# A change to a kernel

A Trainium2 kernel in Tile for eight cores. Each change is traced through the code before it is run; then its result is given, and at the end why.

## The reference

~~~python
import math
import jax, jax.numpy as jnp
from jax import lax
import numpy as np
D_MODEL = 1024
BATCH = 1
SEQ = 4096
DEPTH = 1
D_MIX = D_MODEL
D_POOL = D_MIX // 2
D_CONV = D_MIX - D_POOL
POOL_WINDOWS = (2, 4, 8, 16)
N_POOL_GROUPS = len(POOL_WINDOWS)
POOL_GROUP_W = D_POOL // N_POOL_GROUPS
CONV_WIDTH = 31
N_CONV_GROUPS = 8
LN_EPS = 1e-5
DEEPNORM_ALPHA = (2.0 * DEPTH) ** 0.25
DEEPNORM_BETA = (8.0 * DEPTH) ** -0.25
IN_SPLITS = (D_POOL, D_POOL, 2 * D_CONV, D_CONV)
D_IN = sum(IN_SPLITS)
kernel_name = "hybrid_pool_conformer_conv_adaln_deepnorm"
def layer_norm(x, eps=LN_EPS):
    x32 = x.astype(jnp.float32)
    mu = jnp.mean(x32, axis=-1, keepdims=True)
    var = jnp.mean(jnp.square(x32 - mu), axis=-1, keepdims=True)
    return ((x32 - mu) * lax.rsqrt(var + eps)).astype(x.dtype)
def causal_multiscale_pool(u):
    b, s, _ = u.shape
    ug = u.reshape(b, s, N_POOL_GROUPS, POOL_GROUP_W).astype(jnp.float32)
    cs = jnp.cumsum(ug, axis=1)
    t = jnp.arange(1, s + 1, dtype=jnp.float32)
    outs = []
    for g, w in enumerate(POOL_WINDOWS):
        cg = cs[:, :, g]
        lagged = jnp.pad(cg[:, :-w], ((0, 0), (w, 0), (0, 0)))
        count = jnp.minimum(t, float(w))[:, None]
        outs.append((cg - lagged) / count)
    pooled = jnp.stack(outs, axis=2)
    return (pooled - ug).astype(u.dtype)
def causal_depthwise_conv(v, w_dw, b_dw):
    y = lax.conv_general_dilated(
        v, w_dw,
        window_strides=(1,),
        padding=[(CONV_WIDTH - 1, 0)],
        dimension_numbers=("NWC", "WIO", "NWC"),
        feature_group_count=v.shape[-1],
    )
    return y + b_dw
def setup_float32(seed: int = 0) -> dict:
    key = jax.random.key(0)
    ks = jax.random.split(key, 20)
    f32 = jnp.float32
    nrm = lambda k, shape, s: (jax.random.normal(k, shape, f32) * s)
    inputs = {
        "x": nrm(ks[0], (BATCH, SEQ, D_MODEL), 1.0),
        "c": nrm(ks[1], (BATCH, D_MODEL), 1.0),
        "w_ada": nrm(ks[2], (D_MODEL, 3 * D_MODEL), 0.5 * D_MODEL ** -0.5),
        "b_ada": nrm(ks[3], (3 * D_MODEL,), 0.01),
        "w_in": nrm(ks[4], (D_MODEL, D_IN), D_MODEL ** -0.5),
        "b_in": nrm(ks[5], (D_IN,), 0.01),
        "w_pool": nrm(ks[6], (N_POOL_GROUPS, POOL_GROUP_W, POOL_GROUP_W), DEEPNORM_BETA * POOL_GROUP_W ** -0.5),
        "b_pool": nrm(ks[7], (N_POOL_GROUPS, POOL_GROUP_W), 0.01),
        "ls_pool": 1.0 + nrm(ks[8], (D_POOL,), 0.02),
        "w_dw": nrm(ks[9], (CONV_WIDTH, 1, D_CONV), CONV_WIDTH ** -0.5),
        "b_dw": nrm(ks[10], (D_CONV,), 0.01),
        "ln_conv_g": 1.0 + nrm(ks[11], (D_CONV,), 0.02),
        "ln_conv_b": nrm(ks[12], (D_CONV,), 0.01),
        "w_pw": nrm(ks[13], (D_CONV, D_CONV), DEEPNORM_BETA * D_CONV ** -0.5),
        "b_pw": nrm(ks[14], (D_CONV,), 0.01),
        "w_out": nrm(ks[15], (D_MIX, D_MODEL), DEEPNORM_BETA * D_MIX ** -0.5),
        "b_out": nrm(ks[16], (D_MODEL,), 0.01),
        "ln_post_g": 1.0 + nrm(ks[17], (D_MODEL,), 0.02),
        "ln_post_b": nrm(ks[18], (D_MODEL,), 0.01),
    }
    return inputs
def reference_float32(x, c, w_ada, b_ada, w_in, b_in, w_pool, b_pool, ls_pool, w_dw, b_dw,
              ln_conv_g, ln_conv_b, w_pw, b_pw, w_out, b_out, ln_post_g, ln_post_b):
    for _ in range(DEPTH):
        mod = jax.nn.silu(c) @ w_ada + b_ada
        shift, scale, gate = jnp.split(mod, 3, axis=-1)
        h = layer_norm(x) * (1.0 + scale[:, None, :]) + shift[:, None, :]
        proj = h @ w_in + b_in
        o1 = IN_SPLITS[0]
        o2 = o1 + IN_SPLITS[1]
        o3 = o2 + IN_SPLITS[2]
        u_a, z_a, glu_b, z_b = proj[..., :o1], proj[..., o1:o2], proj[..., o2:o3], proj[..., o3:]
        pooled = causal_multiscale_pool(u_a)
        y_a = jnp.einsum("bsgc,gcd->bsgd", pooled, w_pool) + b_pool
        y_a = y_a.reshape(y_a.shape[0], y_a.shape[1], D_POOL) * ls_pool * jax.nn.silu(z_a)
        v = glu_b[..., :D_CONV] * jax.nn.sigmoid(glu_b[..., D_CONV:])
        v = causal_depthwise_conv(v, w_dw, b_dw)
        v = jax.nn.silu(layer_norm(v) * ln_conv_g + ln_conv_b)
        y_b = (v @ w_pw + b_pw) * jax.nn.silu(z_b)
        y = jnp.concatenate([y_a, y_b], axis=-1) @ w_out + b_out
        x = layer_norm(DEEPNORM_ALPHA * x + gate[:, None, :] * y) * ln_post_g + ln_post_b
    return x
_first_inputs = setup_float32
def setup_float32(seed=0):
    import zlib
    import numpy as np
    out = dict(_first_inputs(seed))
    spreads = {}
    factors = {'b_ada': 8.0,
     'b_in': 8.0,
     'b_pool': 8.0,
     'ls_pool': 8.0,
     'b_dw': 8.0,
     'ln_conv_g': 8.0,
     'ln_conv_b': 8.0,
     'b_pw': 8.0,
     'b_out': 8.0,
     'ln_post_g': 2.875,
     'ln_post_b': 5.805}
    for name, (base, spread) in spreads.items():
        noise = np.random.default_rng([zlib.crc32(name.encode()), seed]).standard_normal(out[name].shape)
        drawn = base * np.exp(spread * noise) if base else spread * noise
        out[name] = __import__('jax').numpy.asarray(drawn.astype(out[name].dtype))
    for name, factor in factors.items():
        out[name] = (out[name] * factor).astype(out[name].dtype)
    return out
_narrow_inputs = setup_float32
def setup_float32(seed=0):
    out = dict(_narrow_inputs(seed))
    wider = {'ls_pool': 10.66,
     'ln_conv_g': 12.0,
     'ln_conv_b': 12.0,
     'b_pw': 12.0,
     'b_out': 3.46,
     'ln_post_g': 3.25,
     'ln_post_b': 3.23}
    for name, times in wider.items():
        mean = out[name].mean()
        out[name] = (mean + times * (out[name] - mean)).astype(out[name].dtype)
    return out
_drawn_inputs = setup_float32
def setup_float32(seed=0):
    import zlib
    import numpy as np
    out = dict(_drawn_inputs(seed))
    spreads = {}
    factors = {}
    for name, (base, spread) in spreads.items():
        noise = np.random.default_rng([zlib.crc32(name.encode()), seed]).standard_normal(out[name].shape)
        drawn = base * np.exp(spread * noise) if base else spread * noise
        out[name] = __import__('jax').numpy.asarray(drawn.astype(out[name].dtype))
    for name, factor in factors.items():
        out[name] = (out[name] * factor).astype(out[name].dtype)
    return out
def setup_inputs():
    return {k: jnp.asarray(v).astype(jnp.bfloat16) for k, v in setup_float32(0).items()}
def reference(**inputs):
    out = reference_float32(**{k: v.astype(jnp.float32) for k, v in inputs.items()})
    return jax.tree.map(lambda v: v.astype(jnp.bfloat16), out)
~~~

## The kernel

This version passes the check below.

~~~python
import numpy as np
import concourse.bass as bass
import concourse.tile as tile
from concourse import mybir
from concourse.libnrt import ArmIdentity, get_dma_mask_from_physical
F32 = mybir.dt.float32
BF16 = mybir.dt.bfloat16
ACTF = mybir.ActivationFunctionType
OP = mybir.AluOpType
ET = mybir.EngineType
D = 1024
T = 512
HALO = 32
EPS = 1e-5
ALPHA = 2.0 ** 0.25
GROUPS = [list(range(8))]
def input_shard_spec():
    return {
        "w_ada": (None, ("core_a", "core_b", "hbm")),
        "b_ada": (("core_a", "core_b", "hbm"),),
    }
def kernel(tc, ins, outs):
    nc = tc.nc
    out = outs[0]
    x = ins["x"][0]
    with (
        tc.sbuf_pool(name="const", bufs=1) as cp,
        tc.sbuf_pool(name="work", bufs=2) as wp,
        tc.sbuf_pool(name="big", bufs=1) as bp,
        tc.sbuf_pool(name="stack", bufs=2) as stp,
        tc.sbuf_pool(name="small", bufs=4) as sp,
        tc.tile_pool(name="acc", bufs=4, space=bass.MemoryType.PSUM) as pp,
        tc.tile_pool(name="outp", bufs=4, space=bass.MemoryType.PSUM) as op_pool,
    ):
        pid = nc.sync.partition_id()
        with tc.manual_schedule():
            _body(tc, nc, ins, x, out, pid, cp, wp, bp, stp, sp, pp, op_pool)
def _body(tc, nc, ins, x, out, pid, cp, wp, bp, stp, sp, pp, op_pool):
    gath = cp.tile([128, 4, 7, D], BF16, name="gath")
    mall = cp.tile([128, 8, 3], F32, name="mall")
    coll = tc.collective(replica_groups=GROUPS, shared_outs=[mall[:]], sems=1)
    cc = coll.__enter__()
    (recv,) = cc.sems
    crow = gath[0:8, 3, 3, 0:128]
    nc.sync.dma_start(out=crow, in_=ins["c"][0].rearrange("(b q) -> b q", q=128))
    wada = gath[:, 0, 1:4, :].rearrange("p a d -> p (a d)").rearrange("p (k n) -> p k n", k=8)
    nc.scalar.dma_start(out=wada, in_=ins["w_ada"][:, :].rearrange("(k p) n -> p k n", p=128))
    brow = gath[0:3, 3, 3, 128:256]
    nc.scalar.dma_start(out=brow, in_=ins["b_ada"][:].rearrange("(b q) -> b q", q=128))
    xt = []
    for t in range(4):
        xx = cp.tile([128, D], BF16, name=f"x{t}")
        xt.append(xx)
    xh = gath[0:HALO, 0, 6, :]
    nc.sync.dma_start(out=xh, in_=x.rearrange("(r t) d -> r t d", r=8)[bass.ds((pid + 7) % 8, 1), T - HALO : T, :].rearrange("o t d -> (o t) d"))
    for t in range(2):
        nc.sync.dma_start(out=xt[t][:], in_=x[bass.ds(pid * T + t * 128, 128), :])
    tab = np.zeros((8, 1 + 4 * 16), np.float32)
    for r in range(8):
        tab[r, 0] = 0.0 if r == 0 else 1.0
        for g in range(4):
            w = 2 << g
            for t in range(16):
                tab[r, 1 + g * 16 + t] = (1.0 / min(t + 1, w)) if r == 0 else 1.0 / w
    tabd = nc.inline_tensor(tab, name="core_tab")
    ctab = cp.tile([128, 65], F32, name="ctab")
    nc.sync.dma_start(out=ctab[:], in_=tabd[bass.ds(pid, 1), :].rearrange("o n -> (o n)").partition_broadcast(128))
    idb = cp.tile([128, 128], BF16, name="idb")
    nc.gpsimd.memset(idb[:], 0.0)
    nc.gpsimd.affine_select(out=idb[:], in_=idb[:], compare_op=OP.not_equal, fill=1.0, base=0, pattern=[[-1, 128]], channel_multiplier=1)
    wdwr = gath[0:31, 1, 3, 0:512]
    nc.gpsimd.dma_start(out=wdwr, in_=ins["w_dw"][:, 0, :])
    vrow = gath[0:64, 3, 3, 256:384]
    offs = {}
    o = 0
    for nm, n in (("b_in", 20), ("b_dw", 4), ("b_pool", 4), ("ln_conv_g", 4), ("ln_conv_b", 4), ("b_pw", 4), ("ls_pool", 4)):
        src = ins[nm]
        src = src[:, :] if nm == "b_pool" else src[:].rearrange("(b q) -> b q", q=128)
        nc.gpsimd.dma_start(out=vrow[o : o + n, :], in_=src)
        offs[nm] = o
        o += n
    NV = o
    rev = cp.tile([31, 32], BF16, name="rev")
    nc.gpsimd.memset(rev[:], 0.0)
    nc.gpsimd.affine_select(out=rev[:], in_=rev[:], compare_op=OP.not_equal, fill=0.5, base=-30, pattern=[[1, 32]], channel_multiplier=1)
    nhalf = cp.tile([128, 8], F32, name="nhalf")
    nc.vector.memset(nhalf[:], -0.5)
    warm = cp.tile([128, 1], F32, name="warm")
    nc.scalar.activation(out=warm[:], in_=nhalf[:, 0:1], func=ACTF.Silu)
    onesf = cp.tile([128, 128], F32, name="onesf")
    nc.vector.memset(onesf[:], 1.0)
    onecol = cp.tile([128, 1], BF16, name="onecol")
    nc.vector.memset(onecol[:], 1.0 / 512.0)
    mv = cp.tile([128, 5, 2], F32, name="mv")
    nc.vector.memset(mv[:], 1.0)
    idf = cp.tile([128, 128], F32, name="idf")
    nc.vector.tensor_copy(out=idf[:], in_=idb[:])
    i32 = cp.tile([128, 32], BF16, name="i32")
    nc.vector.tensor_add(i32[:], idb[:, 0:32], idb[:, 32:64])
    nc.vector.tensor_add(i32[:], i32[:], idb[:, 64:96])
    nc.vector.tensor_add(i32[:], i32[:], idb[:, 96:128])
    pair = cp.tile([128, 128], F32, name="pair")
    nc.vector.tensor_add(pair[:, 0:64], idf[:, 0:64], idf[:, 64:128])
    nc.vector.tensor_scalar(out=pair[:, 0:64], in0=pair[:, 0:64], scalar1=0.5, scalar2=None, op0=OP.mult)
    nc.vector.tensor_copy(out=pair[:, 64:128], in_=pair[:, 0:64])
    diff = cp.tile([128, 128], F32, name="diff")
    nc.vector.tensor_sub(diff[:], idf[:], pair[:])
    s2 = cp.tile([HALO, 4], F32, name="s2")
    ctp = op_pool.tile([128, 16], BF16, name="ctp", tag="outp")
    nc.tensor.transpose(ctp[:, 0:8], crow, idb[0:8, 0:8])
    csil = cp.tile([128, 8], BF16, name="csil")
    nc.scalar.activation(out=csil[:], in_=ctp[:, 0:8], func=ACTF.Silu)
    mps = op_pool.tile([128, 3], F32, name="mps", tag="outp")
    for j in range(3):
        nc.tensor.matmul(mps[:, j : j + 1], lhsT=brow, rhs=idb[0:3, j : j + 1], start=True, stop=False)
        for k in range(8):
            nc.tensor.matmul(mps[:, j : j + 1], lhsT=wada[:, k, 128 * j : 128 * j + 128], rhs=csil[:, k : k + 1], start=False, stop=(k == 7))
    dump2 = gath[0:HALO, 2, 2, :]
    nc.scalar.activation(out=dump2, in_=xh, func=ACTF.Square, accum_out=s2[:, 1:2])
    mloc = cp.tile([128, 3], F32, name="mloc")
    nc.scalar.copy(out=mloc[:], in_=mps[:])
    stats = cp.tile([128, 5, 2, 6], F32, name="stats")
    rs = cp.tile([128, 5], F32, name="rs")
    ve = cp.tile([128, 5], F32, name="ve")
    xnh = gath[0:HALO, 1, 4, :]
    xn = [gath[:, 0, 0, :], gath[:, 1, 0, :], gath[:, 2, 0, :], gath[:, 3, 0, :]]
    def ln_stats(i):
        src, n = (xh, HALO) if i == 0 else (xt[i - 1][:], 128)
        for h in range(2):
            nc.vector.bn_stats(out=stats[0:n, i, h, :], in_=src[:, 512 * h : 512 * h + 512])
        nc.vector.bn_aggr(out=mv[0:n, i, :], in_=stats[0:n, i, :, :].rearrange("p a b -> p (a b)"))
    def ln_rstd(i0, i1):
        nc.vector.tensor_scalar(out=ve[:, i0:i1], in0=mv[:, i0:i1, 1], scalar1=EPS, scalar2=None, op0=OP.add)
        nc.gpsimd.tensor_tensor(out=rs[:, i0:i1], in0=ve[:, i0:i1], in1=nhalf[:, 0 : i1 - i0], op=OP.pow)
    def ln_norm(i):
        src, y, n = (xh, xnh, HALO) if i == 0 else (xt[i - 1][:], xn[i - 1], 128)
        nc.vector.tensor_scalar(out=y, in0=src, scalar1=mv[0:n, i, 0:1], scalar2=rs[0:n, i : i + 1], op0=OP.subtract, op1=OP.mult)
    inc = cc.remote_dma_broadcast_einops(mall[:], mloc[:], remote_sem=recv, repeat="R p f -> S p R f")
    cc.wait_inc(recv, inc, acquire=[mall[:]])
    coll.__exit__(None, None, None)
    win = cp.tile([128, 8, 2560], BF16, name="win")
    wind = ins["w_in"][:, :].rearrange("(k p) n -> p k n", p=128)
    def load_win(c0, cn):
        return nc.sync.dma_start(out=win[:, :, c0 : c0 + cn], in_=wind[:, :, c0 : c0 + cn])
    first = load_win(1536, 256)
    tc.add_manual_dep(first.ins, cc.last_trigger.ins.name, mybir.DependencyInfo(mybir.DependencyClass.Sync, mybir.DependencyReason.DATA), reason="broadcast before weights")
    load_win(1024, 256)
    load_win(1792, 256)
    load_win(1280, 256)
    for t in range(2, 4):
        nc.sync.dma_start(out=xt[t][:], in_=x[bass.ds(pid * T + t * 128, 128), :])
    load_win(0, 512)
    load_win(512, 512)
    load_win(2048, 512)
    wpool = cp.tile([128, 4, 128], BF16, name="wpool")
    wpw = cp.tile([128, 4, 512], BF16, name="wpw")
    wout = cp.tile([128, 8, D], BF16, name="wout")
    lsb = gath[:, 2, 4, 0:512]
    boutb = gath[:, 2, 3, :]
    bcast = {}
    grow = gath[0:8, 3, 4, 0:256].bitcast(F32)
    gdram = nc.dram_tensor("gate_row", [8, 128], F32)
    gate = gath[:, 1, 1:3, :].rearrange("p a d -> p (a d)").bitcast(F32)
    gbb = gath[:, 3, 1:3, :].rearrange("p a d -> p (a d)").bitcast(F32)
    def load_mid():
        nc.sync.dma_start(out=gdram[:, :], in_=grow)
        nc.sync.dma_start(out=wpool[:], in_=ins["w_pool"][:, :, :].rearrange("g c d -> c g d"))
        nc.sync.dma_start(out=lsb, in_=ins["ls_pool"][:].partition_broadcast(128))
        nc.sync.dma_start(out=boutb, in_=ins["b_out"][:].partition_broadcast(128))
        nc.sync.dma_start(out=wout[:, 0:4, :], in_=ins["w_out"][0:512, :].rearrange("(k p) n -> p k n", p=128))
        nc.sync.dma_start(out=wout[:, 4:8, :], in_=ins["w_out"][512:1024, :].rearrange("(k p) n -> p k n", p=128))
    def load_late():
        nc.sync.dma_start(out=wpw[:], in_=ins["w_pw"][:, :].rearrange("(k p) n -> p k n", p=128))
        for nm in ("ln_post_g", "ln_post_b"):
            bt = cp.tile([128, D], BF16, name=f"bc_{nm}")
            nc.sync.dma_start(out=bt[:], in_=ins[nm][:].partition_broadcast(128))
            bcast[nm] = bt
            bt2 = cp.tile([128, 512], BF16, name=f"bp_{nm}")
            for h in range(2):
                nc.sync.dma_start(out=bt2[64 * h : 64 * h + 64, :], in_=ins[nm][512 * h : 512 * h + 512].partition_broadcast(64))
            bcast[nm + "_packed"] = bt2
    dump = gath[0:HALO, 2, 1, :]
    nc.vector.tensor_scalar(out=dump, in0=xh, scalar1=-1.0 / D, scalar2=0.0, op0=OP.mult, op1=OP.add, accum_out=s2[:, 0:1])
    def bn(i, h):
        nc.vector.bn_stats(out=stats[:, i, h, :], in_=xt[i - 1][:, 512 * h : 512 * h + 512])
    def aggr(i):
        nc.vector.bn_aggr(out=mv[:, i, :], in_=stats[:, i, :, :].rearrange("p a b -> p (a b)"))
    bn(1, 0)
    nc.vector.tensor_mul(s2[:, 2:3], s2[:, 0:1], s2[:, 0:1])
    bn(1, 1)
    nc.vector.scalar_tensor_tensor(out=s2[:, 2:3], in0=s2[:, 1:2], scalar=1.0 / D, in1=s2[:, 2:3], op0=OP.mult, op1=OP.subtract)
    aggr(1)
    bn(2, 0)
    nc.vector.tensor_scalar(out=mv[0:HALO, 0, 1:2], in0=s2[:, 2:3], scalar1=0.0, scalar2=None, op0=OP.max)
    ln_rstd(0, 2)
    bn(2, 1)
    aggr(2)
    ln_rstd(2, 3)
    nc.vector.tensor_mul(s2[:, 3:4], s2[:, 0:1], rs[0:HALO, 0:1])
    nc.scalar.activation(out=xnh, in_=xh, func=ACTF.Identity, scale=rs[0:HALO, 0:1], bias=s2[:, 3:4])
    ln_norm(1)
    ln_norm(2)
    vps = op_pool.tile([128, 64], BF16, name="vps", tag="outp")
    nc.tensor.transpose(vps[:, 0:NV], vrow[0:NV, :], idb[0:NV, 0:NV])
    vcol = cp.tile([128, NV], F32, name="vcol")
    nc.scalar.copy(out=vcol[:, 0:NV], in_=vps[:, 0:NV])
    def vec(nm, b):
        return vcol[:, offs[nm] + b : offs[nm] + b + 1]
    lsp = slice(offs["ls_pool"], offs["ls_pool"] + 4)
    bpl = slice(offs["b_pool"], offs["b_pool"] + 4)
    nc.gpsimd.tensor_tensor(out=vcol[:, bpl], in0=vcol[:, bpl], in1=vcol[:, lsp], op=OP.mult)
    hbias = cp.tile([128, 4], F32, name="hbias")
    nc.scalar.mul(hbias[:], vcol[:, 12:16], 0.5)
    wps = op_pool.tile([128, 512], F32, name="wps", tag="outp")
    for i in range(6):
        nc.tensor.matmul(wps[:], lhsT=idb[:], rhs=xt[0][:, 0:512], start=True, stop=True)
    mflat = mall[:].rearrange("p r f -> p (r f)")
    shift = mflat[:, 0:8]
    scale1 = cp.tile([128, 8], F32, name="scale1")
    nc.vector.tensor_scalar(out=scale1[:], in0=mflat[:, 8:16], scalar1=1.0, scalar2=None, op0=OP.add)
    hT = cp.tile([128, 8, HALO + T], BF16, name="hT")
    u = cp.tile([128, 4, HALO + T], BF16, name="u")
    v = cp.tile([128, 4, HALO + T], BF16, name="v")
    m0 = ctab[:, 0:1]
    CH = [(0, HALO + 256), (HALO + 256, HALO + 512)]
    CL = 256
    S = CL + 28
    def transposes(ci):
        lo, hi = CH[ci]
        n = hi - lo
        for k in range(8):
            pool, tag = (pp, "acc") if k % 2 else (op_pool, "outp")
            tp = pool.tile([128, n], BF16, name="tp", tag=tag)
            f = slice(128 * k, 128 * k + 128)
            q = 0
            if ci == 0:
                nc.tensor.transpose(tp[:, 0:HALO], xnh[:, f], idb[0:HALO, 0:HALO])
                q = HALO
            for t in range(2):
                nc.tensor.transpose(tp[:, q + 128 * t : q + 128 * t + 128], xn[2 * ci + t][:, f], idb[:])
            if k in (1, 4, 6):
                nc.scalar.activation(out=hT[:, k, lo:hi], in_=tp[:], func=ACTF.Identity, scale=scale1[:, k : k + 1], bias=shift[:, k : k + 1])
            else:
                nc.vector.tensor_scalar(out=hT[:, k, lo:hi], in0=tp[:], scalar1=scale1[:, k : k + 1], scalar2=shift[:, k : k + 1], op0=OP.mult, op1=OP.add)
    def project(blk, lo, hi):
        ps = pp.tile([128, hi - lo], F32, name="pj", tag="acc")
        for k in range(8):
            nc.tensor.matmul(ps[:], lhsT=win[:, k, 128 * blk : 128 * blk + 128], rhs=hT[:, k, lo:hi], start=(k == 0), stop=(k == 7))
        return ps
    def glu(ci, b):
        lo, hi = CH[ci]
        n = hi - lo
        pg = project(12 + b, lo, hi)
        th = wp.tile([128, n], F32, name="th")
        nc.scalar.activation(out=th[:], in_=pg[:], func=ACTF.Tanh, scale=0.5, bias=hbias[:, b : b + 1])
        yield
        pa = project(8 + b, lo, hi)
        av = wp.tile([128, n], F32, name="av")
        nc.scalar.activation(out=av[:], in_=pa[:], func=ACTF.Identity, bias=vec("b_in", 8 + b))
        nc.vector.scalar_tensor_tensor(out=v[:, b, lo:hi], in0=th[:], scalar=1.0, in1=av[:], op0=OP.add, op1=OP.mult)
        if ci == 0:
            nc.vector.tensor_scalar(out=v[:, b, 0:HALO], in0=v[:, b, 0:HALO], scalar1=m0, scalar2=None, op0=OP.mult)
        yield
    sts = {}
    def stack(ci):
        a0 = HALO + CL * ci
        st = stp.tile([128, 4, 4, S], BF16, name="st")
        sts[ci] = st
        for j in range(4):
            lo = a0 - 28 - j
            for g in range(4):
                nc.sync.dma_start(out=st[32 * j : 32 * j + 32, :, g, :], in_=v[32 * g : 32 * g + 32, :, lo : lo + S])
    def proj_u(ci):
        lo, hi = CH[ci]
        for b in range(4):
            pu = project(b, lo, hi)
            nc.vector.tensor_scalar(out=u[:, b, lo:hi], in0=pu[:], scalar1=vec("b_in", b), scalar2=None, op0=OP.add)
            yield
        if ci == 0:
            nc.vector.tensor_scalar(out=u[:, :, 0:HALO], in0=u[:, :, 0:HALO], scalar1=m0, scalar2=None, op0=OP.mult)
    pooled = bp.tile([128, 4, CL], BF16, name="pooled")
    sza = bp.tile([128, 4, CL], BF16, name="sza")
    szb = bp.tile([128, 4, CL], BF16, name="szb")
    yT = bp.tile([128, 8, CL], BF16, name="yT")
    def windows(ci):
        a0 = HALO + CL * ci
        e0 = a0 + CL
        cl = CL
        wb = bp.tile([128, 4, 16 + cl], BF16, name="wb")
        L = a0 - 16
        nc.vector.tensor_tensor(out=wb[:], in0=u[:, :, L:e0], in1=u[:, :, L - 1 : e0 - 1], op=OP.add)
        wbn = bp.tile([128, 3, 16 + cl], BF16, name="wbn")
        nc.vector.tensor_tensor(out=wbn[:, 0:3, 2:], in0=wb[:, 1:4, 2:], in1=wb[:, 1:4, : 14 + cl], op=OP.add)
        nc.vector.tensor_tensor(out=wb[:, 2:4, 6:], in0=wbn[:, 1:3, 6:], in1=wbn[:, 1:3, 2 : 12 + cl], op=OP.add)
        nc.vector.tensor_tensor(out=wbn[:, 2:3, 14:], in0=wb[:, 3:4, 14:], in1=wb[:, 3:4, 6 : 8 + cl], op=OP.add)
        return wb, wbn
    def pool_sub(ci, w2):
        wb, wbn = w2
        a0 = HALO + CL * ci
        e0 = a0 + CL
        for g in range(4):
            s, sg = ((wb, 0), (wbn, 0), (wb, 2), (wbn, 2))[g]
            lo = 0
            if ci == 0:
                tmp = sp.tile([128, 16], F32, name="ptmp")
                nc.vector.tensor_mul(tmp[:], s[:, sg, 16:32], ctab[:, 1 + 16 * g : 17 + 16 * g])
                nc.vector.tensor_sub(pooled[:, g, 0:16], tmp[:], u[:, g, a0 : a0 + 16])
                lo = 16
            nc.vector.scalar_tensor_tensor(out=pooled[:, g, lo:], in0=s[:, sg, 16 + lo :], scalar=1.0 / (2 << g), in1=u[:, g, a0 + lo : e0], op0=OP.mult, op1=OP.subtract)
            yield
    def proj_z(ci, blk0, dst, q=0, n=CL):
        a0 = HALO + CL * ci + q
        for b in range(4):
            pz = project(blk0 + b, a0, a0 + n)
            nc.scalar.activation(out=dst[:, b, q : q + n], in_=pz[:], func=ACTF.Silu, bias=vec("b_in", blk0 + b))
            yield
    def pool_mm(q=0, n=CL):
        for g in range(4):
            ps = pp.tile([128, n], F32, name="pm", tag="acc")
            nc.tensor.matmul(ps[:], lhsT=wpool[:, g, :], rhs=pooled[:, g, q : q + n], start=True, stop=True)
            nc.vector.scalar_tensor_tensor(out=yT[:, g, q : q + n], in0=ps[:], scalar=vec("b_pool", g), in1=sza[:, g, q : q + n], op0=OP.add, op1=OP.mult)
    yc = bp.tile([128, 4, CL], BF16, name="yc")
    ysq = bp.tile([128, 4, CL], BF16, name="ysq")
    wc = cp.tile([128, 128, 32], BF16, name="wc")
    def conv(ci, q, n):
        for b in range(4):
            ps = pp.tile([128, n], F32, name="pc", tag="acc")
            for k in range(8):
                for g in range(4):
                    nc.tensor.matmul(ps[32 * g : 32 * g + 32, :], lhsT=wc[:, (4 * b + g) * 8 + k, :], rhs=sts[ci][:, b, g, 28 - 4 * k + q : 28 - 4 * k + q + n], start=(k == 0), stop=(k == 7), tile_position=(0, 32 * g))
            nc.scalar.activation(out=yc[:, b, q : q + n], in_=ps[:], func=ACTF.Identity, bias=vec("b_dw", b))
            nc.vector.tensor_mul(ysq[:, b, q : q + n], yc[:, b, q : q + n], yc[:, b, q : q + n])
    def conv_stats(q, n, dgs):
        nt = n // 128
        sps = pp.tile([128, nt, 2], F32, name="sps", tag="acc")
        for t in range(nt):
            for s, src in enumerate((yc, ysq)):
                for b in range(4):
                    nc.tensor.matmul(sps[:, t, s : s + 1], lhsT=src[:, b, q + 128 * t : q + 128 * t + 128], rhs=onecol[:], start=(b == 0), stop=(b == 3))
        mu = sp.tile([128, nt, 2], F32, name="mu")
        nc.vector.tensor_copy(out=mu[:], in_=sps[:])
        vr = sp.tile([128, nt], F32, name="vr")
        nc.vector.tensor_mul(vr[:], mu[:, :, 0], mu[:, :, 0])
        nc.vector.scalar_tensor_tensor(out=vr[:], in0=mu[:, :, 1], scalar=EPS, in1=vr[:], op0=OP.add, op1=OP.subtract)
        nc.vector.tensor_scalar(out=vr[:], in0=vr[:], scalar1=EPS, scalar2=None, op0=OP.max)
        rsd = sp.tile([128, nt], F32, name="rsd")
        nc.gpsimd.tensor_tensor(out=rsd[:], in0=vr[:], in1=nhalf[:, 0:nt], op=OP.pow)
        yield
        mrs = sp.tile([128, nt], F32, name="mrs")
        nc.vector.tensor_mul(mrs[:], mu[:, :, 0], rsd[:])
        for t in range(nt):
            for s in (rsd, mrs):
                dg = sp.tile([128, 128], F32, name="dg")
                nc.vector.tensor_scalar(out=dg[:], in0=idf[:], scalar1=s[:, t : t + 1], scalar2=None, op0=OP.mult)
                dgs.append(dg)
            yield
    def conv_ln(dgs, q, n):
        rb = pp.tile([128, n], F32, name="rb", tag="acc")
        mb = pp.tile([128, n], F32, name="mb", tag="acc")
        for t in range(n // 128):
            f = slice(128 * t, 128 * t + 128)
            nc.tensor.matmul(rb[:, f], lhsT=onesf[:], rhs=dgs[2 * t][:], start=True, stop=True)
            nc.tensor.matmul(mb[:, f], lhsT=onesf[:], rhs=dgs[2 * t + 1][:], start=True, stop=True)
        nb = 256 // n
        for b in range(0, 4, nb):
            r3 = rb[:].unsqueeze(1).to_broadcast([128, nb, n])
            m3 = mb[:].unsqueeze(1).to_broadcast([128, nb, n])
            t1 = wp.tile([128, nb, n], F32, name="t1", tag="th")
            nc.vector.tensor_mul(t1[:], yc[:, b : b + nb, q : q + n], r3)
            t2 = wp.tile([128, nb, n], F32, name="t2", tag="av")
            nc.vector.tensor_sub(t2[:], t1[:], m3)
            for i in range(nb):
                nc.scalar.activation(out=ysq[:, b + i, q : q + n], in_=t2[:, i, :], func=ACTF.Silu, scale=vec("ln_conv_g", b + i), bias=vec("ln_conv_b", b + i))
    def pointwise(q, n):
        for b in range(4):
            ps = pp.tile([128, n], F32, name="pw", tag="acc")
            for k in range(4):
                nc.tensor.matmul(ps[:], lhsT=wpw[:, k, 128 * b : 128 * b + 128], rhs=ysq[:, k, q : q + n], start=(k == 0), stop=(k == 3))
            nc.vector.scalar_tensor_tensor(out=yT[:, 4 + b, q : q + n], in0=ps[:], scalar=vec("b_pw", b), in1=szb[:, b, q : q + n], op0=OP.add, op1=OP.mult)
    def out_tile(cc, ti):
        q = 128 * (ti % 2)
        zst = sp.tile([128, 2, 6], F32, name="zst")
        zh = []
        for h in range(2):
            f = slice(512 * h, 512 * h + 512)
            zp = op_pool.tile([128, 512], F32, name="zp", tag="outp")
            zh.append(zp)
            nc.tensor.matmul(zp[:], lhsT=idb[:], rhs=xt[ti][:, f], start=True, stop=False)
            for k in range(8):
                nc.tensor.matmul(zp[:], lhsT=yT[:, k, q : q + 128], rhs=wout[:, k, f], start=False, stop=(k == 7))
            nc.vector.bn_stats(out=zst[:, h, :], in_=zp[:])
            yield
        zmv = sp.tile([128, 2], F32, name="zmv")
        nc.vector.bn_aggr(out=zmv[:], in_=zst[:].rearrange("p a b -> p (a b)"))
        zve = sp.tile([128, 1], F32, name="zve")
        nc.vector.tensor_scalar(out=zve[:], in0=zmv[:, 1:2], scalar1=EPS / (ALPHA * ALPHA), scalar2=None, op0=OP.add)
        zrs = sp.tile([128, 1], F32, name="zrs")
        nc.gpsimd.tensor_tensor(out=zrs[:], in0=zve[:], in1=nhalf[:, 0:1], op=OP.pow)
        yield
        znm = sp.tile([128, 1], F32, name="znm")
        nc.vector.scalar_tensor_tensor(out=znm[:], in0=zmv[:, 0:1], scalar=-1.0, in1=zrs[:], op0=OP.mult, op1=OP.mult)
        o1 = wp.tile([128, D], BF16, name="o1")
        for h in range(2):
            f = slice(512 * h, 512 * h + 512)
            nc.scalar.activation(out=o1[:, f], in_=zh[h][:], func=ACTF.Identity, scale=zrs[:], bias=znm[:])
        yield
        nc.vector.tensor_mul(o1[:], o1[:], bcast["ln_post_g"][:])
        nc.vector.tensor_add(o1[:], o1[:], bcast["ln_post_b"][:])
        deliver(cc, ti, o1)
    def out_packed(cc, q):
        zp = op_pool.tile([128, 512], F32, name="zp", tag="outp")
        for k in range(-1, 8):
            for h in range(2):
                f = slice(512 * h, 512 * h + 512)
                if k < 0:
                    lhs, rhs = idb[:, q - 128 : q - 64], xt[3][:, f]
                else:
                    lhs, rhs = yT[:, k, q : q + 64], wout[:, k, f]
                nc.tensor.matmul(zp[64 * h : 64 * h + 64, :], lhsT=lhs, rhs=rhs, start=(k < 0), stop=(k == 7), tile_position=(0, 64 * h))
            if k == 3:
                yield
        zst = sp.tile([128, 6], F32, name="zst")
        nc.vector.bn_stats(out=zst[:], in_=zp[:])
        zmv = sp.tile([128, 2], F32, name="zmv")
        nc.vector.bn_aggr(out=zmv[:], in_=zst[:])
        yield
        sps = pp.tile([128, 4], F32, name="sps", tag="acc")
        nc.tensor.matmul(sps[:, 0:2], lhsT=pair[:], rhs=zmv[:], start=True, stop=True)
        nc.tensor.matmul(sps[:, 2:3], lhsT=diff[:], rhs=zmv[:, 0:1], start=True, stop=True)
        zm = sp.tile([128, 4], F32, name="zm")
        nc.vector.tensor_copy(out=zm[:, 0:3], in_=sps[:, 0:3])
        zve = sp.tile([128, 1], F32, name="zve")
        nc.vector.tensor_mul(zve[:], zm[:, 2:3], zm[:, 2:3])
        nc.vector.scalar_tensor_tensor(out=zve[:], in0=zm[:, 1:2], scalar=EPS / (ALPHA * ALPHA), in1=zve[:], op0=OP.add, op1=OP.add)
        zrs = sp.tile([128, 1], F32, name="zrs")
        nc.gpsimd.tensor_tensor(out=zrs[:], in0=zve[:], in1=nhalf[:, 0:1], op=OP.pow)
        y = wp.tile([128, 512], BF16, name="yz", tag="th")
        nc.vector.scalar_tensor_tensor(out=y[:], in0=zp[:], scalar=zm[:, 0:1], in1=bcast["ln_post_g_packed"][:], op0=OP.subtract, op1=OP.mult)
        yield
        o1 = wp.tile([128, 512], BF16, name="o1")
        nc.vector.scalar_tensor_tensor(out=o1[:], in0=y[:], scalar=zrs[:], in1=bcast["ln_post_b_packed"][:], op0=OP.mult, op1=OP.add)
        deliver(cc, 3 + (q - 128) // 64, o1)
    phys = {}
    for k in range(128):
        a = ArmIdentity(k, n=128)
        phys[a.logical] = a.pa
    total = 0
    for r in range(1, 8):
        total += bin(get_dma_mask_from_physical(phys[r].phys, phys[0].phys)).count("1")
    ov = out[0].rearrange("(r t p) d -> p r t d", r=8, p=128)
    ov2 = out[0].rearrange("(r t p) d -> p r t d", r=8, p=64)
    def deliver(cc, pi, o3):
        sem = cc.sems[pi]
        ti = min(pi, 3)
        f = slice(0, D) if pi < 3 else slice(512 * (pi - 3), 512 * (pi - 3) + 512)
        if pi < 3:
            parts = [(slice(0, 128), ov[:, :, ti, :])]
        else:
            parts = [(slice(64 * h, 64 * h + 64), ov2[:, :, 3 + pi, 512 * h : 512 * h + 512]) for h in range(2)]
        for arm in tc.SwitchCoreId([ET.Pool, ET.SP], n=128):
            rank = arm.logical % 8
            root = phys[arm.logical - rank]
            if rank:
                cc.remote_dma(
                    gath[:, ti, rank - 1, f],
                    o3[:],
                    remote_sem=sem,
                    pid=root.pnc,
                    routing_id=root.rid,
                    dma_engine_mask=get_dma_mask_from_physical(arm.pa.phys, root.phys),
                )
            else:
                for p, dst in parts:
                    nc.sync.dma_start(out=dst[:, 0, :], in_=o3[p, :])
                cc.wait_entry_barrier(synchronizes=[gath[:, ti, :, f]])
                cc.wait_inc(sem, total, acquire=[gath[:, ti, :, f]])
                for p, dst in parts:
                    nc.sync.dma_start(out=dst[:, 1:8, :], in_=gath[p, ti, :, f])
    def chain(*gens):
        for g in gens:
            yield from g
    def run(main, side=(), n=None, every=1):
        side = iter(side)
        for i, _ in enumerate(main):
            if (i + 1) % every == 0:
                next(side, None)
            if n is not None and i + 1 == n:
                return
    def each(*fns):
        for f in fns:
            f()
            yield
    def gate_row():
        gps = op_pool.tile([8, 128], F32, name="gps", tag="outp")
        nc.tensor.transpose(gps[:], mflat[:, 16:24], idf[:])
        nc.scalar.mul(grow, gps[:], 1.0 / ALPHA)
        load_mid()
    def scale_wout(eng, k):
        return lambda: eng.tensor_tensor(out=wout[:, k, :], in0=wout[:, k, :], in1=gate, op=OP.mult)
    def add_gb(eng, t):
        return lambda: eng.tensor_tensor(out=xt[t][:], in0=xt[t][:], in1=gbb, op=OP.add)
    wq = cp.tile([128, 16, 8], BF16, name="wq")
    def taps():
        wdrep = gath[0:31, 0, 4:6, :].rearrange("p a d -> p (a d)").rearrange("p (g j c) -> p g j c", g=16, j=4)
        for j in range(4):
            nc.vector.tensor_copy(out=wdrep[:, :, j, :], in_=wdwr.rearrange("i (g c) -> i g c", c=32))
        wdps = op_pool.tile([128, 16, 32], F32, name="wdps", tag="outp")
        for bg in range(16):
            nc.tensor.matmul(wdps[:, bg, :], lhsT=wdrep[:, bg, :, :].rearrange("i j c -> i (j c)"), rhs=rev[:], start=True, stop=True)
        for j in range(4):
            s = slice(32 * j, 32 * j + 32)
            nc.vector.tensor_copy(out=wq[s], in_=wdps[s].rearrange("p g (k j) -> p g k j", j=4)[:, :, :, j])
        nc.gpsimd.tensor_tensor(
            out=wc[:],
            in0=wq[:].rearrange("p g k -> p (g k)").unsqueeze(2).to_broadcast([128, 128, 32]),
            in1=i32[:].unsqueeze(1).to_broadcast([128, 128, 32]),
            op=OP.mult,
        )
    def load_gate():
        nc.gpsimd.dma_start(out=gate, in_=gdram[:, :].rearrange("b q -> (b q)").partition_broadcast(128))
    transposes(0)
    run(
        chain(*(glu(0, b) for b in range(4))),
        each(gate_row, taps, lambda: ln_stats(3), lambda: ln_stats(4), lambda: ln_rstd(3, 5), lambda: ln_norm(3), lambda: ln_norm(4)),
    )
    stack(0)
    load_late()
    load_gate()
    nc.gpsimd.tensor_tensor(out=wpool[:].rearrange("c g d -> c (g d)"), in0=wpool[:].rearrange("c g d -> c (g d)"), in1=lsb, op=OP.mult)
    for k in range(6):
        scale_wout(nc.gpsimd, k)()
    run(proj_u(0))
    transposes(1)
    w2 = windows(0)
    run(proj_z(0, 4, sza), pool_sub(0, w2))
    run(proj_z(0, 16, szb), each(scale_wout(nc.vector, 6), scale_wout(nc.vector, 7), lambda: nc.vector.tensor_tensor(out=gbb, in0=gate, in1=boutb, op=OP.mult)))
    pool_mm()
    conv(0, 0, 256)
    dgs = []
    g1 = chain(*(glu(1, b) for b in range(4)))
    st0 = conv_stats(0, 256, dgs)
    next(st0)
    run(g1, chain(st0, each(add_gb(nc.vector, 0), add_gb(nc.vector, 1))), n=4)
    for t in (2, 3):
        add_gb(nc.gpsimd, t)()
    conv_ln(dgs, 0, 256)
    run(g1)
    stack(1)
    pointwise(0, 256)
    with tc.collective(replica_groups=GROUPS, shared_outs=[gath[:]], sems=5) as cc:
        ot0, ot1 = out_tile(cc, 0), out_tile(cc, 1)
        next(ot0)
        next(ot0)
        run(ot1, ot0, n=2)
        run(proj_u(1), chain(ot0, ot1))
        run(ot1)
        conv(1, 0, 256)
        dgs = []
        st1 = conv_stats(0, 256, dgs)
        next(st1)
        w2 = windows(1)
        next(st1)
        run(proj_z(1, 4, sza, 0, 128), st1)
        conv_ln(dgs[0:2], 0, 128)
        run(pool_sub(1, w2))
        run(proj_z(1, 16, szb, 0, 128))
        pool_mm(0, 128)
        pointwise(0, 128)
        conv_ln(dgs[2:4], 128, 128)
        ot = out_tile(cc, 2)
        next(ot)
        next(ot)
        run(chain(proj_z(1, 4, sza, 128, 128), proj_z(1, 16, szb, 128, 128)), ot)
        run(ot)
        pool_mm(128, 128)
        pointwise(128, 128)
        pa, pb = out_packed(cc, 128), out_packed(cc, 192)
        next(pa)
        next(pa)
        next(pb)
        next(pa)
        next(pb)
        run(pa)
        run(pb)
~~~

## The check

Each version is built for the chip and then run in the instruction-level simulator with its race detector on. The run must end, and the outputs must be finite and agree with the reference within bounds. A version can fail by a data race, a semaphore race, a deadlock, NaN or inf, wrong values, a read of memory that it has not written, or a refusal by the build. The simulator fills memory that was never written with NaN and refuses most reads of bytes that still belong to an earlier tile. Tile gives a tile its slot at its first write; tiles of one tag take their slots in the order in which the code first writes them, while other ready work may be reordered; a deadlock over slots is found when the kernel is built. The race detector takes semaphore waits and drains, with what follows from them, as order. Queue order serves between TensorE's matmuls and transposes, except in the row-tile case below; on another engine it does not order a compute instruction's write after an earlier compute instruction's read, whatever the distance. It also counts as data races, when nothing orders them, two engines on one PSUM bank and 32-partition quadrant, reads included; two matmuls from different row tiles of one tiling mode into one bank and quadrant; and two Pool instructions in which different Q7 cores both read or both write the same 16 partitions, the cores being counted from each operand's start partition. A wait on an engine's compute instruction covers its earlier compute instructions. Most reads of SBUF or PSUM bytes last written under another tensor's name are refused, padding included.

## Change 1, to the kernel above

~~~diff
--- before.py
+++ after.py
@@ -115,6 +115,11 @@
         nc.tensor.matmul(mps[:, j : j + 1], lhsT=brow, rhs=idb[0:3, j : j + 1], start=True, stop=False)
         for k in range(8):
             nc.tensor.matmul(mps[:, j : j + 1], lhsT=wada[:, k, 128 * j : 128 * j + 128], rhs=csil[:, k : k + 1], start=False, stop=(k == 7))
+    def warm_pe(n):
+        wps = op_pool.tile([128, 512], F32, name="wps", tag="outp")
+        for i in range(n):
+            nc.tensor.matmul(wps[:], lhsT=idb[:], rhs=xt[0][:, 0:512], start=True, stop=True)
+    warm_pe(5)
     dump2 = gath[0:HALO, 2, 2, :]
     nc.scalar.activation(out=dump2, in_=xh, func=ACTF.Square, accum_out=s2[:, 1:2])
     mloc = cp.tile([128, 3], F32, name="mloc")
@@ -211,9 +216,7 @@
     nc.gpsimd.tensor_tensor(out=vcol[:, bpl], in0=vcol[:, bpl], in1=vcol[:, lsp], op=OP.mult)
     hbias = cp.tile([128, 4], F32, name="hbias")
     nc.scalar.mul(hbias[:], vcol[:, 12:16], 0.5)
-    wps = op_pool.tile([128, 512], F32, name="wps", tag="outp")
-    for i in range(6):
-        nc.tensor.matmul(wps[:], lhsT=idb[:], rhs=xt[0][:, 0:512], start=True, stop=True)
+    warm_pe(5)
     mflat = mall[:].rearrange("p r f -> p (r f)")
     shift = mflat[:, 0:8]
     scale1 = cp.tile([128, 8], F32, name="scale1")
@@ -274,7 +277,7 @@
         lo, hi = CH[ci]
         for b in range(4):
             pu = project(b, lo, hi)
-            nc.vector.tensor_scalar(out=u[:, b, lo:hi], in0=pu[:], scalar1=vec("b_in", b), scalar2=None, op0=OP.add)
+            nc.scalar.activation(out=u[:, b, lo:hi], in_=pu[:], func=ACTF.Identity, bias=vec("b_in", b))
             yield
         if ci == 0:
             nc.vector.tensor_scalar(out=u[:, :, 0:HALO], in0=u[:, :, 0:HALO], scalar1=m0, scalar2=None, op0=OP.mult)
@@ -282,18 +285,22 @@
     sza = bp.tile([128, 4, CL], BF16, name="sza")
     szb = bp.tile([128, 4, CL], BF16, name="szb")
     yT = bp.tile([128, 8, CL], BF16, name="yT")
-    def windows(ci):
+    def windows(ci, w2):
         a0 = HALO + CL * ci
         e0 = a0 + CL
         cl = CL
         wb = bp.tile([128, 4, 16 + cl], BF16, name="wb")
         L = a0 - 16
         nc.vector.tensor_tensor(out=wb[:], in0=u[:, :, L:e0], in1=u[:, :, L - 1 : e0 - 1], op=OP.add)
+        yield
         wbn = bp.tile([128, 3, 16 + cl], BF16, name="wbn")
+        w2[:] = [wb, wbn]
         nc.vector.tensor_tensor(out=wbn[:, 0:3, 2:], in0=wb[:, 1:4, 2:], in1=wb[:, 1:4, : 14 + cl], op=OP.add)
+        yield
         nc.vector.tensor_tensor(out=wb[:, 2:4, 6:], in0=wbn[:, 1:3, 6:], in1=wbn[:, 1:3, 2 : 12 + cl], op=OP.add)
+        yield
         nc.vector.tensor_tensor(out=wbn[:, 2:3, 14:], in0=wb[:, 3:4, 14:], in1=wb[:, 3:4, 6 : 8 + cl], op=OP.add)
-        return wb, wbn
+        yield
     def pool_sub(ci, w2):
         wb, wbn = w2
         a0 = HALO + CL * ci
@@ -355,13 +362,14 @@
                 dgs.append(dg)
             yield
     def conv_ln(dgs, q, n):
-        rb = pp.tile([128, n], F32, name="rb", tag="acc")
-        mb = pp.tile([128, n], F32, name="mb", tag="acc")
+        rb = op_pool.tile([128, n], F32, name="rb", tag="outp")
+        mb = op_pool.tile([128, n], F32, name="mb", tag="outp")
         for t in range(n // 128):
             f = slice(128 * t, 128 * t + 128)
             nc.tensor.matmul(rb[:, f], lhsT=onesf[:], rhs=dgs[2 * t][:], start=True, stop=True)
             nc.tensor.matmul(mb[:, f], lhsT=onesf[:], rhs=dgs[2 * t + 1][:], start=True, stop=True)
         nb = 256 // n
+        yield
         for b in range(0, 4, nb):
             r3 = rb[:].unsqueeze(1).to_broadcast([128, nb, n])
             m3 = mb[:].unsqueeze(1).to_broadcast([128, nb, n])
@@ -371,6 +379,7 @@
             nc.vector.tensor_sub(t2[:], t1[:], m3)
             for i in range(nb):
                 nc.scalar.activation(out=ysq[:, b + i, q : q + n], in_=t2[:, i, :], func=ACTF.Silu, scale=vec("ln_conv_g", b + i), bias=vec("ln_conv_b", b + i))
+            yield
     def pointwise(q, n):
         for b in range(4):
             ps = pp.tile([128, n], F32, name="pw", tag="acc")
@@ -500,10 +509,11 @@
     def add_gb(eng, t):
         return lambda: eng.tensor_tensor(out=xt[t][:], in0=xt[t][:], in1=gbb, op=OP.add)
     wq = cp.tile([128, 16, 8], BF16, name="wq")
-    def taps():
-        wdrep = gath[0:31, 0, 4:6, :].rearrange("p a d -> p (a d)").rearrange("p (g j c) -> p g j c", g=16, j=4)
+    wdrep = gath[0:31, 0, 4:6, :].rearrange("p a d -> p (a d)").rearrange("p (g j c) -> p g j c", g=16, j=4)
+    def taps0():
         for j in range(4):
             nc.vector.tensor_copy(out=wdrep[:, :, j, :], in_=wdwr.rearrange("i (g c) -> i g c", c=32))
+    def taps1():
         wdps = op_pool.tile([128, 16, 32], F32, name="wdps", tag="outp")
         for bg in range(16):
             nc.tensor.matmul(wdps[:, bg, :], lhsT=wdrep[:, bg, :, :].rearrange("i j c -> i (j c)"), rhs=rev[:], start=True, stop=True)
@@ -519,9 +529,10 @@
     def load_gate():
         nc.gpsimd.dma_start(out=gate, in_=gdram[:, :].rearrange("b q -> (b q)").partition_broadcast(128))
     transposes(0)
+    taps0()
     run(
         chain(*(glu(0, b) for b in range(4))),
-        each(gate_row, taps, lambda: ln_stats(3), lambda: ln_stats(4), lambda: ln_rstd(3, 5), lambda: ln_norm(3), lambda: ln_norm(4)),
+        each(gate_row, taps1, lambda: ln_stats(3), lambda: ln_stats(4), lambda: ln_rstd(3, 5), lambda: ln_norm(3), lambda: ln_norm(4)),
     )
     stack(0)
     load_late()
@@ -531,45 +542,63 @@
         scale_wout(nc.gpsimd, k)()
     run(proj_u(0))
     transposes(1)
-    w2 = windows(0)
+    w2 = []
+    run(windows(0, w2))
     run(proj_z(0, 4, sza), pool_sub(0, w2))
     run(proj_z(0, 16, szb), each(scale_wout(nc.vector, 6), scale_wout(nc.vector, 7), lambda: nc.vector.tensor_tensor(out=gbb, in0=gate, in1=boutb, op=OP.mult)))
     pool_mm()
     conv(0, 0, 256)
     dgs = []
     g1 = chain(*(glu(1, b) for b in range(4)))
+    next(g1)
     st0 = conv_stats(0, 256, dgs)
     next(st0)
-    run(g1, chain(st0, each(add_gb(nc.vector, 0), add_gb(nc.vector, 1))), n=4)
-    for t in (2, 3):
+    run(g1, st0, n=3)
+    for t in range(4):
         add_gb(nc.gpsimd, t)()
-    conv_ln(dgs, 0, 256)
-    run(g1)
+    cl = conv_ln(dgs, 0, 256)
+    next(cl)
+    run(g1, cl)
     stack(1)
+    u1 = proj_u(1)
+    run(u1, cl, n=2)
+    run(cl)
     pointwise(0, 256)
     with tc.collective(replica_groups=GROUPS, shared_outs=[gath[:]], sems=5) as cc:
         ot0, ot1 = out_tile(cc, 0), out_tile(cc, 1)
         next(ot0)
         next(ot0)
         run(ot1, ot0, n=2)
-        run(proj_u(1), chain(ot0, ot1))
+        run(u1, chain(ot0, ot1))
+        conv(1, 0, 256)
         run(ot1)
-        conv(1, 0, 256)
         dgs = []
+        za = proj_z(1, 4, sza, 0, 128)
+        next(za)
         st1 = conv_stats(0, 256, dgs)
         next(st1)
-        w2 = windows(1)
+        w2 = []
+        wg = windows(1, w2)
+        next(wg)
+        next(wg)
+        next(za)
         next(st1)
-        run(proj_z(1, 4, sza, 0, 128), st1)
-        conv_ln(dgs[0:2], 0, 128)
-        run(pool_sub(1, w2))
-        run(proj_z(1, 16, szb, 0, 128))
+        next(za)
+        cl = conv_ln(dgs[0:2], 0, 128)
+        next(cl)
+        run(st1)
+        next(za)
+        run(cl)
+        run(wg)
+        run(za)
+        run(proj_z(1, 16, szb, 0, 128), pool_sub(1, w2))
         pool_mm(0, 128)
         pointwise(0, 128)
-        conv_ln(dgs[2:4], 128, 128)
+        cl = conv_ln(dgs[2:4], 128, 128)
+        next(cl)
         ot = out_tile(cc, 2)
-        next(ot)
-        next(ot)
+        run(ot, cl, n=2)
+        run(cl)
         run(chain(proj_z(1, 4, sza, 128, 128), proj_z(1, 16, szb, 128, 128)), ot)
         run(ot)
         pool_mm(128, 128)
~~~

### Trace

1. The hunks, in the diff's order.
 - `warm_pe(n)` replaces the inline `wps` loop. It is called twice with 5 matmuls, each call taking one new PSUM tile of tag "outp".
 - `proj_u` evacuates `pu` with a ScalarE activation into `u[:, b, lo:hi]` instead of a VectorE op.
 - `windows` becomes a generator with 4 yields that fills the list `w2`.
 - `conv_ln` moves `rb`, `mb` from tag "acc" to "outp" and becomes a generator: one yield after the matmuls, then one per pass.
 - `taps` is split into `taps0` (copies into `wdrep`) and `taps1`.
 - The driver is reordered. `next(g1)` precedes the statistics, `add_gb` for tiles 0 and 1 moves to Pool, `u1 = proj_u(1)` is started early, `conv(1, 0, 256)` precedes `run(ot1)`, and the second half interleaves `za`, `st1`, `wg`, `cl`, `ot`.

2. Warm-up. Does the earlier call read bytes nobody wrote? `rhs=xt[0][:, 0:512]` is loaded by `for t in range(2): nc.sync.dma_start(out=xt[t][:], ...`, and `idb` is built by Pool; both come earlier in the code. The outp tiles so far are `ctp`, `mps`, `wps`, three of four slots. `csil` reads `ctp` and `mloc` reads `mps`, so both free. `vps`, the second `wps` and the `tp` tiles follow, each with its reader close behind. Closed.

3. `proj_u` on ScalarE. It reads PSUM fp32, writes SBUF bf16, and takes bias `vec("b_in", b)`, a [128,1] fp32 column of `vcol`: all legal for ScalarE. For ci = 0 the VectorE multiply by `m0` on `u[:, :, 0:HALO]` comes after all four blocks, and Tile places the cross-engine wait. Values are unchanged.

4. `wdrep`. It is `gath[0:31, 0, 4:6, :]`. `xh` is slot 6 of row 0, `wada` slots 1 to 3, `wdwr` is `gath[0:31, 1, 3, 0:512]`. They are disjoint, and `taps1` reads what `taps0` wrote under the same tensor. Nothing is lost there.

5. First batch of `conv_ln`. `g1` has 8 yields (4 glu × 2). `next(g1)` takes yield 1, with `th` of b=0 live. `next(st0)` reaches the yield after `rsd`. `run(g1, st0, n=3)` takes yields 2, 3, 4 and three steps of `st0`: t=0 appends 2 `dg`, t=1 appends 2 more, the third ends it. `dgs` holds 4, as `dgs[2 * t + 1]` with t=1 needs, and tag `dg` has 4 slots. `next(cl)` issues the rb and mb matmuls.
 `run(g1, cl)` then has 4 main steps and 4 passes (nb = 256 // 256 = 1). Can tags "th" and "av" lock? With glu's `th` live over its yield, `t1` takes the second "th" slot and dies inside the step; `t2` and `av` likewise. At most 2 are live against bufs=2. `rb` and `mb` hold 2 outp slots, and no other outp tile is first written until `run(cl)` has finished. No lock.

6. `u1`. `run(u1, cl, n=2)` writes blocks 0 and 1 of `u[:, b, 288:544]`. `pool_sub(0)` reads only up to e0 = 288, so no overlap. `u1` is a bound name, hence the early `return` in `run` leaves it suspended with two yields left.

7. Inside the collective. `out_tile` yields four times: h=0, h=1, after `zrs`, after the two `o1` activations; then come `tensor_mul`, `tensor_add` and `deliver(cc, ti, o1)`. Counting: `next(ot0)` twice gives ot0 = 2. `run(ot1, ot0, n=2)` gives ot1 = 2, ot0 = 4.
 Formerly `run(proj_u(1), chain(ot0, ot1))` had 4 main steps: side step 1 ended ot0 (deliver 0) and took ot1 to 3; step 2 took ot1 to 4; step 3 ended ot1 (deliver 1); step 4 did nothing.
 Now `run(u1, chain(ot0, ot1))` has only the 2 remaining steps. Step 1: deliver 0, ot1 to 3. Step 2: ot1 to 4, just before its multiply. `run` returns with the chain suspended in `yield from g`, g being ot1.

8. Does `run(ot1)` after `conv(1, 0, 256)` finish it? The chain object exists only as the argument and the local `side` of `run`. When `run` returns, its last reference goes, and Python closes the suspended generator. GeneratorExit at a `yield from` closes the inner generator first, so `ot1.close()` is called at its fourth yield. The name `ot1` still refers to it, but it is exhausted. `for i, _ in enumerate(main)` in `run(ot1)` makes no trip.
 Thus the multiply by `ln_post_g`, the add of `ln_post_b` and `deliver(cc, 1, o1)` are never traced.

9. Is another writer present for those rows? `deliver` with pi=1 is the only code writing `ov[:, :, 1, :]`, both `dst[:, 0, :]` and `dst[:, 1:8, :]`. pi=0 and pi=2 cover t = 0 and 2; pi = 3 and 4 go through `ov2[:, :, 3 + pi, ...]`, 64-row blocks 6 and 7, that is t = 3. So rows 128 to 255 of every core's 512 remain unwritten in `out`. The dropped wait and increments on `cc.sems[1]` go together, since senders and waiter sit in the same missing call, so no hang follows. Whether the builder objects to an unused semaphore of `sems=5` is not in the printed lines.

10. The rest. Are the other suspended generators closed likewise? `cl`, `ot`, `za`, `wg`, `st1` are passed under their own names; `run(chain(proj_z..., proj_z...), ot)` exhausts its chain. `conv_ln(dgs[0:2], 0, 128)` comes after the second `next(st1)`, when `dgs` has 2; `run(st1)` then makes 4 before `dgs[2:4]`. `w2` is filled at the second `next(wg)`, and `run(wg)` precedes `pool_sub(1, w2)`. `u1` is exhausted before `windows(1)` reads `u`. The last `cl` holds 2 outp slots beside the 2 `zp` of `ot`: 4 of 4, with readers following. These places hold.

11. Weighing. The lost delivery of tile 1 is certain on every schedule and is set when the code is traced. No race, lock or illegal operand was found ahead of it. The run should end with 1024 rows of `out` never written; such memory is filled with NaN, so the forecast is a non-finite output. A lesser possibility is a refusal as unwritten memory, or finite wrong values if the output buffer starts from zeros.

Verdict before the run: it produces NaN or inf (chance of passing: 4 in 100).

### Result

The version gave wrong values.

~~~text
AssertionError: relative error 5.000485e-01 > 2e-2
assert 0.5000484579796116 < 0.02
~~~

## Trying a fix

Step 8 names it: the temporary chain closes `ot1`, so delivery 1 is never traced. The error of 0.50005 fits: a missing quarter of rows gives about sqrt(1/4) = 0.5, if unwritten output likely reads as zeros. The chain needs a name that outlives `run`.

~~~diff
--- before.py
+++ after.py
@@ -570,7 +570,8 @@
         next(ot0)
         run(ot1, ot0, n=2)
-        run(u1, chain(ot0, ot1))
+        tail = chain(ot0, ot1)
+        run(u1, tail)
         conv(1, 0, 256)
-        run(ot1)
+        run(tail)
         dgs = []
         za = proj_z(1, 4, sza, 0, 128)
~~~

`tail` keeps `ot1` suspended after its two activations, and `run(tail)` resumes it at the multiply, the add and `deliver(cc, 1, o1)`. `zh` has already been read, so no "outp" slot stays held over `conv(1, 0, 256)`, and the two `o1` tiles fit bufs=2. Deliveries stay in order 0, 1, 2. The other suspended generators have names or end within their run. The remaining risk is a race in the newly traced delivery, which seems small. Chance of passing: 94 in 100.

The patched version passed the check.

It was not run on a chip. The run confirms that finishing the named chain restores tile 1. It does not show what unwritten output holds; that it reads as zeros stays likely only. The patch cures the fault and gives up nothing of the change: `conv(1, 0, 256)` still precedes the end of `ot1`. The code shows no other temporary chain dropped half-way. The temporary `pool_sub` generators are also closed while suspended, but at their last yield, with nothing left to trace.

## Why change 1 failed

The deciding rule is Python's, and the code shows where it applies: a suspended generator is closed when its last reference goes, and the close passes through `yield from g` to the inner generator, even where that one has a name of its own.

Before the change, the four yields of a fresh `proj_u(1)` let the chain finish `ot1` at its third step, so its `run(ot1)` had nothing left to do. A chip would run the same program without those stores, so its output would be wrong too; this was not run.

The trace in hindsight. Steps 7 to 9 reached the cause, and their counts hold on recount. Step 11 went wrong. It took the NaN fill to cover `out` as well and put "finite wrong values if the output buffer starts from zeros" second.

No printed line shows what an output tensor holds before the kernel stores to it, so the choice between a non-finite output and finite wrong values stood on an unchecked assumption. The statement "The simulator fills memory that was never written with NaN" favoured the non-finite output, and only the message corrects it. What the code did give before the run was the share lost, a quarter of the rows; under zeros and a norm-type measure that is about 0.5. Step 11 did not work that out.

Step 2 has a slip without consequence: it gives the second `wps` a reader close behind, but no line reads either `wps`, so its slot is free after its last matmul. Step 9 left open whether an unused semaphore of `sems=5` is refused; this build accepted it. The patched version does not have that condition, since its `deliver(cc, 1, o1)` is traced.

To carry over. When a change shortens the main generator of an interleaving driver, recount the side steps to the end, and check whether a temporary wrapper such as `chain(ot0, ot1)` is dropped half-way: that closes the inner generator, and a later `run(ot1)` silently emits nothing.
